# A change to a kernel

A Trainium2 kernel in raw Bass. Each change is traced through the code before it is run; then its result is given, and at the end why.

## The inputs

From the reference program:

~~~python
D_MODEL = 1024
BATCH = 1
SEQ = 512
DEPTH = 2
ROPE_THETA = 500000.0
NORM_EPS = 1e-6
Q_BLOCK = 128
NEG_INF = -1e30
MLA_HEADS = 8
MLA_Q_RANK = 256
MLA_KV_RANK = 128
MLA_NOPE_DIM = 64
MLA_ROPE_DIM = 32
MLA_V_DIM = 64
MLA_QK_DIM = MLA_NOPE_DIM + MLA_ROPE_DIM
NSA_HEADS = 8
NSA_KV_HEADS = 2
NSA_GROUP = NSA_HEADS // NSA_KV_HEADS
NSA_HEAD_DIM = 64
NSA_ROT_DIM = NSA_HEAD_DIM // 4
NSA_BRANCHES = 3
CMP_LEN = 32
CMP_STRIDE = 16
CMP_HIDDEN = 128
SLC_LEN = 64
SLC_TOPK = 16
WINDOW = 512
FORCE_SCORE = 1e6
D_MIX = MLA_HEADS * MLA_V_DIM + NSA_HEADS * NSA_HEAD_DIM
D_FF = 2816
CONV_WIDTH = 3
IN_SPLITS = (MLA_Q_RANK, MLA_KV_RANK, MLA_ROPE_DIM, NSA_HEADS * NSA_HEAD_DIM,
             NSA_BRANCHES * 2 * NSA_KV_HEADS * NSA_HEAD_DIM, NSA_HEADS * NSA_BRANCHES)
IN_COLS = sum(IN_SPLITS)
SPLIT_POINTS = tuple(int(v) for v in np.cumsum(IN_SPLITS)[:-1])
kernel_name = 'hybrid_mla_nsa_convffn'
_drawn_inputs = setup_inputs
def setup_inputs(seed: int = 0) -> dict:
    key = jax.random.key(seed)
    ks = jax.random.split(key, 20)
    def nrm(k, shape, scale):
        return jax.random.normal(k, shape, jnp.float32) * scale
    return {
        'x': nrm(ks[0], (BATCH, SEQ, D_MODEL), 1.0),
        'attn_norm': 1.0 + nrm(ks[1], (DEPTH, D_MODEL), 0.02),
        'w_in': nrm(ks[2], (DEPTH, D_MODEL, IN_COLS), D_MODEL ** -0.5),
        'mla_q_norm': 1.0 + nrm(ks[3], (DEPTH, MLA_Q_RANK), 0.02),
        'mla_kv_norm': 1.0 + nrm(ks[4], (DEPTH, MLA_KV_RANK), 0.02),
        'mla_w_uq': nrm(ks[5], (DEPTH, MLA_Q_RANK, MLA_HEADS * MLA_QK_DIM), MLA_Q_RANK ** -0.5),
        'mla_w_ukv': nrm(ks[6], (DEPTH, MLA_KV_RANK, MLA_HEADS * (MLA_NOPE_DIM + MLA_V_DIM)), MLA_KV_RANK ** -0.5),
        'nsa_gate_bias': nrm(ks[7], (DEPTH, NSA_HEADS * NSA_BRANCHES), 0.02),
        'nsa_cmp_pos': nrm(ks[8], (DEPTH, 2, CMP_LEN, NSA_HEAD_DIM), 0.1),
        'nsa_cmp_w1': nrm(ks[9], (DEPTH, 2, CMP_LEN * NSA_HEAD_DIM, CMP_HIDDEN), (CMP_LEN * NSA_HEAD_DIM) ** -0.5),
        'nsa_cmp_b1': nrm(ks[10], (DEPTH, 2, CMP_HIDDEN), 0.02),
        'nsa_cmp_w2': nrm(ks[11], (DEPTH, 2, CMP_HIDDEN, NSA_HEAD_DIM), CMP_HIDDEN ** -0.5),
        'w_out': nrm(ks[12], (DEPTH, D_MIX, D_MODEL), D_MIX ** -0.5),
        'ffn_norm': 1.0 + nrm(ks[13], (DEPTH, D_MODEL), 0.02),
        'ffn_w_up': nrm(ks[14], (DEPTH, D_MODEL, 2 * D_FF), D_MODEL ** -0.5),
        'ffn_conv_w': nrm(ks[15], (DEPTH, CONV_WIDTH, 2 * D_FF), CONV_WIDTH ** -0.5),
        'ffn_conv_b': nrm(ks[16], (DEPTH, 2 * D_FF), 0.02),
        'ffn_w_down': nrm(ks[17], (DEPTH, D_FF, D_MODEL), D_FF ** -0.5),
        'final_norm': 1.0 + nrm(ks[18], (D_MODEL,), 0.02),
    }
def setup_inputs(seed=0):
    import zlib
    import numpy as np
    out = dict(_drawn_inputs(seed))
    spreads = {}
    factors = {'attn_norm': 6.397,
     'mla_q_norm': 8.0,
     'mla_kv_norm': 8.0,
     'nsa_gate_bias': 8.0,
     'nsa_cmp_b1': 8.0,
     'ffn_conv_b': 2.718,
     'final_norm': 8.37,
     'ffn_norm': 3.126}
    for name, (base, spread) in spreads.items():
        noise = np.random.default_rng([zlib.crc32(name.encode()), seed]).standard_normal(out[name].shape)
        drawn = base * np.exp(spread * noise) if base else spread * noise
        out[name] = __import__('jax').numpy.asarray(drawn.astype(out[name].dtype))
    for name, factor in factors.items():
        out[name] = (out[name] * factor).astype(out[name].dtype)
    return out
~~~

## The kernel

This version passes the check below. Parts that the changes do not touch are left out, as marked.

~~~python
from contextlib import ExitStack
import numpy as np
import concourse.bass as bass
from concourse import mybir
F32 = mybir.dt.float32
F32R = mybir.dt.float32r
BF16 = mybir.dt.bfloat16
ALU = mybir.AluOpType
ACT = mybir.ActivationFunctionType
AX = mybir.AxisListType.X
P = 128
D = 1024
S = 512
L = 2
T = S // P
# ... lines 16 to 19 left out
H = 8
QR, KVR, ROPE, NOPE, VD = 256, 128, 32, 64, 64
# ... lines 22 to 25 left out
BR = 3
# ... lines 27 to 31 left out
FT = DFF // P
# ... lines 33 to 39 left out
HALF = D // 2
# ... lines 41 to 52 left out
C_TAP, C_CB = 0, TAPS * 2 * FT
# ... lines 54 to 56 left out
SLOTS = 4
POS_WIN = 2
POS_UKV = POS_WIN + CH * KD // 2
# ... lines 60 to 68 left out
RAW_POS = [p for p in range(POS_WIN, POS_END) if not POS_CMP + 4 <= p < POS_WOUT]
# ... lines 70 to 80 left out
PER_LAYER = {
    "x_done": 2 * T, "sd_done": 2 * T, "hn_done": 2 * T, "tp_done": 4 * T, "hh_done": 4 * T,
    "hl_done": 4 * T,
    "hi_done": len(SPLIT_POS), "lo_done": len(SPLIT_POS), "split_used": len(USED_POS), "cmp_used": 4,
# ... lines 85 to 89 left out
    "sc_done": U, "max_done": U, "exp_done": U, "p_done": U, "t_done": U, "pt_done": U, "pv_done": U // 2,
    "oh_done": H, "ol_done": H,
    "k_twice": G, "it_tp": NI, "it_act": NI, "it_dve": NI,
    "pos_ready": 1, "kcz_ready": 1, "hid_out": 1, "hid_tp": 1, "hid_in": 1, "gelu_in": 1, "gelu_exp": 1, "hid_ready": 1, "kvc_acc": 1, "kch_done": 1,
    "kvc_ready": 1, "cs_acc": G, "cs_out": G, "cs_back": 2, "cs_in": 2, "cs_max": 1, "cs_factor": 1,
    "cs_sub": 1, "cs_exp": 1, "pc_done": 1, "pc_tp": G, "pct_ready": G,
# ... lines 96 to 102 stand in the diff
    return sum(p <= pos for p in positions)
def before_in_slot(pos):
    same = [p for p in RAW_POS if p % SLOTS == pos % SLOTS]
    earlier = [p for p in same if p < pos]
    return (0, earlier[-1]) if earlier else (-1, same[-1])
def split_before_in_slot(pos):
# ... lines 109 to 111 left out
def rope_tables(dim):
    inv = (np.float32(THETA) ** (-np.arange(0, dim, 2, dtype=np.float32) / np.float32(dim))).astype(np.float32)
    ang = np.arange(S, dtype=np.float32)[:, None] * inv[None, :]
    return np.cos(ang).astype(np.float32), np.sin(ang).astype(np.float32)
def shape_constants():
# ... lines 117 to 121 left out
    table = np.concatenate([np.ones((NOPE, S)), np.concatenate([c, c], 1).T, np.concatenate([-s, s], 1).T], 0)
# ... lines 123 to 148 left out
def hybrid_layers(nc, a, out):
    with ExitStack() as ctx:
        def sb(name, shape, dt=F32, scope=ctx):
            return scope.enter_context(nc.sbuf_tensor(name, shape, dt))
        x = sb("x", [P, T, D])
        under = ExitStack()
        kst = []
        for name in ("k_operand", "v_operand"):
            sb(name + "_below", [P, KD - 2, S], F32, under)
            kst.append(sb(name, [P, MT, CMP_COLS], F32, under))
        under.close()
        ht_hi = sb("ht_hi", [P, KD, S], F32R)
        ht_lo = sb("ht_lo", [P, KD, S], F32R)
# ... lines 162 to 164 left out
        probs = sb("probs", [P, 3, 2, S])
# ... lines 166 to 170 left out
        table = sb("table", [P, S])
# ... lines 172 to 178 left out
        eps = sb("eps", [P, 1])
        ms = sb("ms", [P, T])
        sd = sb("sd", [P, T])
        rstd = sb("rstd", [P, T])
        lat_ms = sb("lat_ms", [P, 2 * T])
        lat_sd = sb("lat_sd", [P, 2 * T])
# ... lines 185 to 201 left out
        qs = sb("qs", [P, 8, S], F32R, sparse)
        ks = sb("ks", [P, 8, S], F32R, sparse)
        sparse.close()
        qm = sb("qm", [P, 8, S], F32, attn)
        km = sb("km", [P, 8, S], F32, attn)
        vm = sb("vm", [P, T, H * VD], F32, attn)
        attn.close()
        ffn = ExitStack()
        g_all = sb("g_all", [P, FT, S], F32, ffn)
        g_hi = sb("g_hi", [P, 2, S], F32R, ffn)
        g_lo = sb("g_lo", [P, 2, S], F32R, ffn)
        conv = sb("conv", [P, 2, 2, S], F32, ffn)
        silu = sb("silu", [P, 2, S], F32, ffn)
        ffn.close()
# ... lines 216 to 221 stand in the diff
        hid_rows = kpe_t[:, 0, :, :].rearrange("p t n -> p (t n)")
        hid_flat = hid[:, :, :, :].rearrange("p a g c -> p (a g c)")
        gelu_t = tmp_pool[:, :, :, :].rearrange("p a h c -> p (a h c)")[:, 0:2 * G * NCP]
        scp = vm[:, 0:2, :].rearrange("p a (t h c) -> p (a t) h c", t=T // 2, h=H)
        sc3 = scp.rearrange("p t h c -> p (t h) c")
        def st(n):
            return cstat[:, n, :, :].rearrange("p t h -> p (t h)")
        def wide(n):
            return st(n).unsqueeze(2).broadcast_to([P, T * H, NCP])
        cs_t = [b[:, MT // 2:MT, :].rearrange("p m c -> p (m c)") for b in kst]
        pct = vm[:, 2:4, :]
        ps = ctx.enter_context(nc.psum_tensor("ps", [P, 8, S], F32))
        def sem(name):
            return ctx.enter_context(nc.semaphore(name))
        x_done = sem("x_done")
        sd_done = sem("sd_done")
        hn_done = sem("hn_done")
# ... lines 239 to 242 left out
        lo_done = sem("lo_done")
        split_used = sem("split_used")
# ... lines 245 to 305 left out
        gh_done = sem("gh_done")
        gl_done = sem("gl_done")
        out_acc = sem("out_acc")
        pj = [pj_act, pj_dve]
        raw_loaded = [sem(f"raw_loaded{s}") for s in range(SLOTS)]
        x_loaded = [sem(f"x_loaded{t}") for t in range(T)]
        ident_loaded = sem("ident_loaded")
        const_loaded = sem("const_loaded")
# ... lines 314 to 319 stand in the diff
        dve_chain = ctx.enter_context(nc.semaphore("dve_chain"))
        pool_chain = ctx.enter_context(nc.semaphore("pool_chain"))
        def settle(eng):
            eng.sem_inc(settled, 1)
        block = ctx.enter_context(nc.Block())
        consts = [(causal, "c_causal"), (table, "c_table"), (rope, "c_rope"),
                  (cmask, "c_cmask"), (rowok, "c_rowok")]
        SMALL = 9
        def wslot(buf, pos, shape):
            n = int(np.prod(shape))
            v = buf[:, pos % SLOTS, 0:n]
# ... lines 331 to 339 stand in the diff
                    sp.wait_ge(cmp_used, at(cmp_used, l, nth(CMP_POS, prev)))
# ... lines 341 to 349 stand in the diff
                        kp = KP_LAST[n] if c == CH - 1 else n
                        load(l, POS_WIN + c * KD // 2 + n, w_in[:, 2 * kp:2 * kp + 2, c * CW:(c + 1) * CW], [2, CW])
                load(l, POS_UKV, a["mla_w_ukv"][bass.ds(l, 1), :, :].rearrange("o p n -> (o p) n"), [H * 2 * NOPE])
                uq = a["mla_w_uq"][bass.ds(l, 1), :, :].rearrange("o (k p) n -> p (o k) n", p=P)
                for k in range(2):
                    load(l, POS_UQ + k, uq[:, k, :], [H * QK])
                w1 = a["nsa_cmp_w1"][bass.ds(l, 1), :, :, :].rearrange("o a (m p) n -> p (o a m) n", p=P)
# ... lines 357 to 359 left out
                w_out = a["w_out"][bass.ds(l, 1), :, :].rearrange("o (k p) n -> p (o k) n", p=P)
                for k in range(KD):
                    load(l, POS_WOUT + k, w_out[:, k, :], [D])
                up = a["ffn_w_up"][bass.ds(l, 1), :, :].rearrange("o (k p) n -> p (o k) n", p=P)
                def load_up(f, pos, turn):
                    for uv in range(2):
                        load(l, pos + uv, up[:, :, bass.ds(f * P + uv * DFF, P)], [KD, P], turn)
                load_up(0, POS_UP, 0)
                load_up(1, POS_UP + 2, 0)
                with sp.Fori(1, FT // 2) as j:
                    for e in range(2):
                        load_up(2 * j + e, POS_UP + SLOTS + 2 * e, (j - 1) * SLOTS)
                down = a["ffn_w_down"][bass.ds(l, 1), :, :].rearrange("o (k p) n -> (o k) p n", p=P)
                with sp.Fori(0, FT // SLOTS) as j:
                    for e in range(SLOTS):
                        load(l, POS_DOWN + e, down[bass.ds(SLOTS * j + e, 1), :, :].rearrange("k p n -> (k p) n"),
                             [D], j * SLOTS)
                for k in range(FT // SLOTS * SLOTS, FT):
                    load(l, POS_DOWN + k, down[k, :, :], [D])
            for t in range(T):
                sp.wait_ge(hn_done, at(hn_done, L, t + 1))
                sp.dma_start(out[0, t * P:(t + 1) * P, :], hn[:, t % 2, :]).then_inc(out_done[t % 2], 16)
            for slot in out_done:
                sp.wait_ge(slot, 16 * T // 2)
# ... lines 384 to 387 left out
        def split(l, pos, turn=0):
            return at(lo_done, l, nth(SPLIT_POS, pos) + turn)
        def used(l, pos, turn=0):
            return at(split_used, l, nth(USED_POS, pos) + turn)
# ... lines 392 to 405 left out
        def split_hi(act, l, pos, turn=0, turns=0):
            act.wait_ge(raw_loaded[(pos) % SLOTS], landed(l, pos, turns))
            back, prev = split_before_in_slot(pos)
            if prev in MLA_POS:
                act.wait_ge(qk_acc, at(qk_acc, l, 3 * H // 2))
            else:
                act.wait_ge(split_used, at(split_used, l, back * len(USED_POS) + nth(USED_POS, prev) + turn))
            for d, r, (d0, d1), (r0, r1) in pieces_map(pos):
                last = nc.scalar.activation(d(w_hi)[:, :, d0:d1], r(raw)[:, :, r0:r1], ACT.Copy)
            last.then_inc(hi_done, 1)
        def split_lo(dve, l, pos, turn=0):
            dve.wait_ge(hi_done, at(hi_done, l, nth(SPLIT_POS, pos) + turn))
            for d, r, (d0, d1), (r0, r1) in pieces_map(pos):
                last = nc.vector.tensor_tensor(d(w_lo)[:, :, d0:d1], r(raw)[:, :, r0:r1],
                                               d(w_hi)[:, :, d0:d1].bitcast(F32), ALU.subtract)
            last.then_inc(lo_done, 1)
# ... lines 422 to 437 left out
        def score_banks(u):
            n = (unit(u)[0] + 1) * P
            if u >= U_MLA and 2 * n <= S:
# ... lines 441 to 443 left out
        def _(pool):
            ch = Steps(2 * (T + T * BR) + 3)
            tt = nc.gpsimd.tensor_tensor
            def rotate(t, v, heads):
                c = rope[:, t, 0:ROT].unsqueeze(1).broadcast_to([P, heads, ROT])
                s = rope[:, t, ROT:2 * ROT].rearrange("p (a b) -> p a b", a=2).unsqueeze(1)\
                    .broadcast_to([P, heads, 2, ROT // 2])
                m0, m1 = tmp_pool[:, 0, 0:heads, :], tmp_pool[:, 1, 0:heads, :]
                tt(m0, v, c, ALU.mult)
                swapped = v.rearrange("p h (a b) -> p h a b", a=2)[:, :, ::-1, :]
# ... lines 454 to 464 stand in the diff
                    .then_inc(small_loaded, 16)
                pool.dma_start(gate_b[:, :], bd(a["nsa_gate_bias"][bass.ds(l, 1), :], H * BR)).then_inc(small_loaded, 16)
                w2 = a["nsa_cmp_w2"][bass.ds(l, 1), :, :, :].rearrange("o a p n -> p (o a) n")
                pool.dma_start(cmp_w2[:, 0, :], w2[:, 0, :]).then_inc(small_loaded, 16)
                pool.dma_start(cmp_w2[:, 1:3, :], w2).then_inc(small_loaded, 16)
                pool.dma_start(rows[0:2 * FT, 0:TAPS, :], a["ffn_conv_w"][bass.ds(l, 1), :, :]
                               .rearrange("o a (f p) -> f (o a) p", p=P)).then_inc(small_loaded, 16)
                pool.dma_start(rows[0:2 * FT, TAPS, :], a["ffn_conv_b"][bass.ds(l, 1), :]
                               .rearrange("o (f p) -> (o f) p", p=P)).then_inc(small_loaded, 16)
                pool.dma_start(rows[0:2 * MT, TAPS + 1, :].rearrange("m (j d) -> m j d", d=HD),
                               a["nsa_cmp_pos"][bass.ds(l, 1), :, :, :]
                               .rearrange("o a (m j) d -> (o a m) j d", j=2)).then_inc(small_loaded, 16)
                pool.dma_start(rows[0:2, TAPS + 2, :], a["nsa_cmp_b1"][bass.ds(l, 1), :, :]
# ... lines 478 to 480 left out
                tt(gate_e[:, :, :], proj[:, :, COL_GATE:COLS],
                   gate_b[:, :].unsqueeze(1).broadcast_to([P, T, H * BR]), ALU.add).then_inc(gate_in, 1)
                for t in range(T):
                    last = rotate(t, proj[:, t, COL_Q:COL_KV].rearrange("p (h d) -> p h d", h=H)[:, :, 0:ROT], H)
                    last.then_inc(pool_chain, 1)
                    pool.wait_ge(pool_chain, ch.next())
                pool.sem_inc(q_roped, 1)
                for t in range(T):
                    for b in range(BR):
# ... lines 490 to 492 left out
                        pool.wait_ge(pool_chain, ch.next())
                pool.sem_inc(k_roped, 1)
                for kv in range(2):
                    pos = cols[:, C_POS + kv * MT:C_POS + (kv + 1) * MT].unsqueeze(2).broadcast_to([P, MT, 2])
# ... lines 497 to 499 left out
                settle(pool)
                tt(gelu_t, hid_flat, hid_flat, ALU.mult).then_inc(pool_chain, 1)
                pool.wait_ge(pool_chain, ch.next())
                settle(pool)
                nc.gpsimd.tensor_scalar(gelu_t, gelu_t, 0.044715, 1.0, ALU.mult, ALU.add).then_inc(pool_chain, 1)
                pool.wait_ge(pool_chain, ch.next())
                tt(gelu_t, gelu_t, hid_flat, ALU.mult).then_inc(pool_chain, 1)
                pool.wait_ge(pool_chain, ch.next())
                settle(pool)
                nc.gpsimd.tensor_scalar(gelu_t, gelu_t, -50.0, None, ALU.max).then_inc(gelu_in, 1)
                pool.wait_ge(cmp_used, at(cmp_used, l, 4))
                settle(pool)
# ... lines 512 to 514 left out
                def twice(g):
                    pool.wait_ge(it_dve, at(it_dve, l, ITEMS.index(("k", g)) + 1))
                    settle(pool)
# ... lines 518 to 527 left out
                tt(sc3, sc3, wide(1), ALU.mult).then_inc(pc_done, 1)
                pool.wait_ge(pc_done, at(pc_done, l, 1))
                twice(1)
                pool.wait_ge(t_done, at(t_done, l, U))
                settle(pool)
                pool.dma_start(norm_g[:, :], a["ffn_norm"][bass.ds(l, 1), :].broadcast_to([P, D])).then_inc(g_loaded, 16)
                ch.end_layer("pool")
            pool.wait_ge(hn_done, at(hn_done, L, 0))
            pool.dma_start(norm_g[:, :], a["final_norm"].rearrange("(o d) -> o d", o=1).broadcast_to([P, D]))\
# ... lines 537 to 543 stand in the diff
            activate = nc.scalar.activation
            def norm_stats(l, w, t):
                act.wait_ge(x_done, at(x_done, l, w * T + t + 1))
                activate(ps[:, 2 * t:2 * t + 2, :], x[:, t, :].rearrange("p (a n) -> p a n", a=2), ACT.Square,
                                 scale=D ** -0.5, accum_out=ms[:, t:t + 1]).then_inc(act_chain, 1)
                act.wait_ge(act_chain, ch.next())
                activate(sd[:, t:t + 1], ms[:, t:t + 1], ACT.Sqrt, bias=eps[:, :]).then_inc(sd_done, 1)
            def norm_hi(l, w, t):
                for b in range(2):
                    act.wait_ge(tp_done, at(tp_done, l, 2 * (w * T + t) + b + 1))
                    activate(ht_hi[:, 4 * b:4 * b + 4, t * P:(t + 1) * P],
# ... lines 555 to 574 stand in the diff
                        activate(proj[:, t, c * CW:(c + 1) * CW], ps[:, 4 * (c % 2) + t, 0:CW], ACT.Copy)\
                            .then_inc(pj_act, 1)
                def win_splits(c):
                    for kp in range(KD // 2):
                        split_hi(act, l, POS_WIN + c * KD // 2 + kp)
                win_splits(1)
# ... lines 581 to 583 left out
                for t in range(T):
                    activate(ps[:, t, 0:QR], proj[:, t, 0:QR], ACT.Square, scale=QR ** -0.5,
                             accum_out=lat_ms[:, 2 * t:2 * t + 1])
                    last = activate(ps[:, t, QR:QR + KVR], proj[:, t, QR:QR + KVR], ACT.Square, scale=KVR ** -0.5,
                                    accum_out=lat_ms[:, 2 * t + 1:2 * t + 2])
                last.then_inc(act_chain, 1)
                act.wait_ge(act_chain, ch.next())
                activate(lat_sd[:, :], lat_ms[:, :], ACT.Sqrt, bias=eps[:, :]).then_inc(lat_sq, 1)
# ... lines 592 to 594 left out
                split_hi(act, l, POS_UKV)
                evac_chunk(2)
                split_hi(act, l, POS_UQ)
                for n in range(3):
                    act.wait_ge(lat_tp, at(lat_tp, l, n + 1))
                    activate(ht_hi[:, LAT + n, :], ps[:, n, :], ACT.Copy).then_inc(lat_hi, 1)
                act.wait_ge(lat_tp, at(lat_tp, l, 4))
                for n in range(4):
                    last = activate(km[NOPE:P, 2 * n, :], ps[0:2 * ROPE, 3, :], ACT.Copy)
                last.then_inc(lat_hi, 1)
                split_hi(act, l, POS_UQ + 1)
                evac_chunk(3)
                def k_rows(pair, bank):
                    act.wait_ge(qk_acc, at(qk_acc, l, 3 * pair + 2))
                    for e in range(2):
                        last = activate(km[0:NOPE, 4 * (pair % 2) + 2 * e, :], ps[e * NOPE:(e + 1) * NOPE, bank, :], ACT.Copy)
                    last.then_inc(k_ready, 1)
                k_rows(0, 1)
                for n in range(T):
                    t = T - 1 - n
                    act.wait_ge(v_acc, at(v_acc, l, n + 1))
                    activate(vm[:, t, :], ps[:, 4 + t, :], ACT.Copy).then_inc(v_ready, 1)
                def exps(u):
# ... lines 618 to 622 left out
                    for s in range(2):
                        last = activate(probs[:, u % 3, s, 0:n], sc[:, s, :], ACT.Exp,
                                        bias=nmax[:, u % 4, s:s + 1], accum_out=rsum[:, u % 4, s:s + 1])
                    last.then_inc(exp_done, 1)
                def evac_pt(u):
# ... lines 628 to 632 left out
                    activate(pt_half(u)[:, :, 0:b, q:q + P], ps[:, 4:6, 0:n].rearrange("p a (b q) -> p a b q", q=P),
                             ACT.Copy).then_inc(pt_done, 1)
                def evac_out(pair, bank):
                    act.wait_ge(pv_done, at(pv_done, l, pair_done(pair)))
                    activate(ht_hi[:, pair, :], ps[:, bank, :], ACT.Copy).then_inc(oh_done, 1)
# ... lines 638 to 652 left out
                for s in range(U + LAG):
# ... lines 654 to 660 left out
                    if s == 2:
                        act.wait_ge(gate_in, at(gate_in, l, 1))
                        activate(gates[:, :, :], gate_e[:, :, :], ACT.Exp, scale=-1.0).then_inc(gate_exp, 1)
# ... lines 664 to 672 left out
                    if s == HID_STEP:
                        act.wait_ge(cmp_used, at(cmp_used, l, 4))
                        activate(hid_rows, ps[:, 7, 0:CHID], ACT.Copy).then_inc(hid_out, 1)
                    if s == HIDT_STEP + 1:
                        act.wait_ge(gelu_in, at(gelu_in, l, 1))
                        activate(gelu_t, gelu_t, ACT.Exp, scale=-2.0 * (2.0 / np.pi) ** 0.5).then_inc(gelu_exp, 1)
# ... lines 679 to 683 left out
                    if s in CS_STEP:
                        g = CS_STEP.index(s)
                        act.wait_ge(cs_acc, at(cs_acc, l, g + 1))
                        activate(cs_t[g], ps[:, 7, :], ACT.Copy).then_inc(cs_out, 1)
                    if s == CS_MAX_STEP + 1:
                        act.wait_ge(cs_sub, at(cs_sub, l, 1))
                        activate(scp, scp, ACT.Exp).then_inc(cs_exp, 1)
                    if s in PC_STEP:
                        g = PC_STEP.index(s)
                        act.wait_ge(pc_tp, at(pc_tp, l, g + 1))
                        activate(pct[:, g, :], ps[:, 7, :], ACT.Copy).then_inc(pct_ready, 1)
# ... lines 695 to 704 left out
                norm_stats(l, 1, 3)
                norm_hi(l, 1, 2)
                split_hi(act, l, POS_UP + 1)
                norm_hi(l, 1, 3)
                split_hi(act, l, POS_UP + 2)
                split_hi(act, l, POS_UP + 3)
                def up_tail(f, fl, pos_turn):
                    for uv in range(2):
                        act.wait_ge(split_used, used(l, POS_UP + 2 * fl + uv, pos_turn))
                        tap = cols[:, bass.ds(C_TAP + 2 * 2 * FT + f + uv * FT, 1)]
                        bias = cols[:, bass.ds(C_CB + f + uv * FT, 1)]
                        activate(conv[:, fl, uv, :], ps[:, 4 * fl + uv, :], ACT.Identity, bias=bias, scale=tap)\
                            .then_inc(t0_done, 1)
                    act.wait_ge(conv_done, at(conv_done, l, pos_turn // 2 + fl + 1))
                    activate(silu[:, fl, :], conv[:, fl, 0, :], ACT.Silu).then_inc(silu_done, 1)
                with act.Fori(0, FT // 2 - 1) as j:
                    for e in range(2):
                        up_tail(2 * j + e, e, 4 * j)
                        for uv in range(2):
                            p = 2 * e + uv
                            split_hi(act, l, POS_UP + SLOTS + p, SLOTS * j, j)
                def g_split_hi(k, n, turn=0):
                    act.wait_ge(g_done, at(g_done, l, min(n + 1, FT) + turn))
                    if n >= 2:
                        act.wait_ge(split_used, used(l, POS_DOWN + n - 2, turn))
                    activate(g_hi[:, n % 2, :].unsqueeze(1), g_all[:, bass.ds(k, 1), :], ACT.Copy)\
# ... lines 731 to 733 left out
                for e in range(2):
                    up_tail(FT - 2 + e, e, 2 * (FT - 2))
                    for uv in range(2):
                        split_hi(act, l, POS_DOWN + 2 * e + uv)
                for n in range(SLOTS):
                    g_split_hi(n + 2, n + 2)
                    split_hi(act, l, POS_DOWN + SLOTS + n)
                with act.Fori(0, DOWN_TURNS) as j:
                    for e in range(SLOTS):
                        g_split_hi(SLOTS * j + SLOTS + e + 2, SLOTS + e + 2, SLOTS * j)
                        split_hi(act, l, POS_DOWN + 2 * SLOTS + e, SLOTS * j, j)
                for n in range(SLOTS * (DOWN_TURNS + 1), FT - 2):
                    g_split_hi(n + 2, n + 2)
                    if n + SLOTS < FT:
                        split_hi(act, l, POS_DOWN + n + SLOTS)
                ch.end_layer("act")
            for t in range(T):
                act.wait_ge(x_done, at(x_done, L, t + 1))
                ins = activate(ps[:, 2 * t:2 * t + 2, :], x[:, t, :].rearrange("p (a n) -> p a n", a=2), ACT.Square,
                               scale=D ** -0.5, accum_out=ms[:, t:t + 1])
                ins.then_inc(act_chain, 1)
                act.wait_ge(act_chain, L * ch.per_layer + t + 1)
                activate(sd[:, t:t + 1], ms[:, t:t + 1], ACT.Sqrt, bias=eps[:, :]).then_inc(sd_done, 1)
        @block.vector
        def _(dve):
            ch = Steps(0)
            v = nc.vector
            tt, stt = v.tensor_tensor, v.scalar_tensor_tensor
            ch.per_layer = 2 * T + 3 + U_MLA + 2 * U_NSA + 6 + FT
            dve.sem_inc(lo_done, CREDIT["lo_done"])
# ... lines 764 to 777 stand in the diff
                        dve.wait_ge(out_done[t % 2], 16 * (t // 2))
                    else:
                        dve.wait_ge(tp_done, at(tp_done, l, 2 * (w * T + t - 2) + 2))
                stt(out=hn[:, t % 2, :], in0=x[:, t, :], scalar=rstd[:, t:t + 1], in1=norm_g[:, :], op0=ALU.mult,
                    op1=ALU.mult).then_inc(hn_done, 1)
            def norm_lo(l, w, t):
                for b in range(2):
                    dve.wait_ge(hh_done, at(hh_done, l, 2 * (w * T + t) + b + 1))
                    r = (slice(None), slice(4 * b, 4 * b + 4), slice(t * P, (t + 1) * P))
# ... lines 787 to 818 stand in the diff
                            dve.wait_ge(win_acc, at(win_acc, l, c * (T - 1) + t + 1))
                        else:
                            dve.wait_ge(split_used, used(l, POS_WIN + (c + 1) * KD // 2 - 1))
                        v.tensor_copy(proj[:, t, c * CW:(c + 1) * CW], ps[:, 4 * (c % 2) + t, 0:CW])\
                            .then_inc(pj_dve, 1)
                def win_splits(c):
                    for kp in range(KD // 2):
                        split_lo(dve, l, POS_WIN + c * KD // 2 + kp)
# ... lines 827 to 836 left out
                tt(kpe_t[:, 0, :, :], kp, rc, ALU.mult)
                tt(kpe_t[:, 1, :, :].rearrange("p t (a b) -> p t a b", a=2),
                           kp.rearrange("p t (a b) -> p t a b", a=2)[:, :, ::-1, :], rs, ALU.mult).then_inc(dve_chain, 1)
                dve.wait_ge(dve_chain, ch.next())
                twice = lambda n: kpe_t[:, n, :, :].unsqueeze(2).broadcast_to([P, T, 2, ROPE])
                tt(kpe_r[:, :, :, :], twice(0), twice(1), ALU.add).then_inc(kpe_ready, 1)
                dve.wait_ge(lat_sq, at(lat_sq, l, 1))
                v.reciprocal(lat_rstd[:, :], lat_sd[:, :]).then_inc(dve_chain, 1)
                dve.wait_ge(dve_chain, ch.next())
                for t in range(T):
                    stt(out=proj[:, t, 0:QR], in0=proj[:, t, 0:QR], scalar=lat_rstd[:, 2 * t:2 * t + 1],
                        in1=lat_g[:, 0:QR], op0=ALU.mult, op1=ALU.mult)
                    last = stt(out=proj[:, t, QR:QR + KVR], in0=proj[:, t, QR:QR + KVR],
                               scalar=lat_rstd[:, 2 * t + 1:2 * t + 2], in1=lat_g[:, QR:QR + KVR], op0=ALU.mult,
                               op1=ALU.mult)
# ... lines 852 to 857 left out
                split_lo(dve, l, POS_UKV)
                evac_chunk(2)
                split_lo(dve, l, POS_UQ)
# ... lines 861 to 864 left out
                split_lo(dve, l, POS_UQ + 1)
                evac_chunk(3)
                def q_rows(n, bank):
                    dve.wait_ge(qk_acc, at(qk_acc, l, 3 * (n // 2) + (1, 3)[n % 2]))
                    tt(qm[:, 2 * (n % 4), :], ps[:, bank, :], table[:, :], ALU.mult).then_inc(q_ready, 1)
# ... lines 870 to 876 left out
                def scale_probs(u):
# ... lines 878 to 880 left out
                    dve.wait_ge(dve_chain, ch.next())
                    r = rinv
                    if u >= U_MLA:
                        i, pair, branch = unit(u)
                        c = BR * 2 * (pair - H // 2) + 1 + branch
                        tt(rgate[:, u % 4, :], rinv[:, u % 4, :], gates[:, i, c:c + BR + 1:BR],
                           ALU.mult).then_inc(dve_chain, 1)
                        dve.wait_ge(dve_chain, ch.next())
# ... lines 889 to 914 left out
                def cs_mask(b):
                    t2 = slice(b * T // 2, (b + 1) * T // 2)
                    dve.wait_ge(cs_back, at(cs_back, l, b + 1))
                    tt(scp[:, t2, :, :], ps[:, 7, :].rearrange("p (t h c) -> p t h c", t=T // 2, h=H),
                       cmask[:, t2, :].unsqueeze(2).broadcast_to([P, T // 2, H, NCP]), ALU.add).then_inc(cs_in, 1)
# ... lines 920 to 922 left out
                def cs_scale():
                    dve.wait_ge(cs_exp, at(cs_exp, l, 1))
                    v.tensor_reduce(st(1), sc3, AX, ALU.add).then_inc(dve_chain, 1)
                    dve.wait_ge(dve_chain, ch.next())
                    v.reciprocal(st(2), st(1)).then_inc(dve_chain, 1)
                    dve.wait_ge(dve_chain, ch.next())
                    tt(cstat[:, 0, :, :], cstat[:, 2, :, :], gates[:, :, 0:H * BR:BR], ALU.mult).then_inc(dve_chain, 1)
                    dve.wait_ge(dve_chain, ch.next())
                    tt(cstat[:, 1, :, :], cstat[:, 0, :, :],
                       rowok[:, :].unsqueeze(2).broadcast_to([P, T, H]), ALU.mult).then_inc(cs_factor, 1)
                for s in range(U + LAG):
# ... lines 934 to 937 left out
                    if s == HIDT_STEP + 1:
# ... lines 939 to 941 left out
                        dve.wait_ge(dve_chain, ch.next())
# ... lines 943 to 948 left out
                    if s == HIDT_STEP + 2:
                        dve.wait_ge(gelu_exp, at(gelu_exp, l, 1))
                        v.tensor_scalar(gelu_t, gelu_t, 1.0, None, ALU.add).then_inc(dve_chain, 1)
                        dve.wait_ge(dve_chain, ch.next())
                        v.reciprocal(gelu_t, gelu_t).then_inc(dve_chain, 1)
                        dve.wait_ge(dve_chain, ch.next())
                        tt(hid_flat, hid_flat, gelu_t, ALU.mult).then_inc(hid_ready, 1)
# ... lines 956 to 971 left out
                    if s == 3:
                        dve.wait_ge(gate_exp, at(gate_exp, l, 1))
                        v.tensor_scalar(gates[:, :, :], gates[:, :, :], 1.0, None, ALU.add).then_inc(dve_chain, 1)
                        dve.wait_ge(dve_chain, ch.next())
# ... lines 976 to 997 left out
                split_lo(dve, l, POS_UP + 1)
                norm_lo(l, 1, 3)
                split_lo(dve, l, POS_UP + 2)
                split_lo(dve, l, POS_UP + 3)
                def up_tail(f, fl, turn):
                    for tap in (1, 0):
                        for uv in range(2):
# ... lines 1005 to 1007 left out
                            c = cols[:, bass.ds(C_TAP + tap * 2 * FT + f + uv * FT, 1)]
                            ins = stt(out=conv[:, fl, uv, back:S], in0=ps[:, 4 * fl + uv, 0:S - back], scalar=c,
                                      in1=conv[:, fl, uv, back:S], op0=ALU.mult, op1=ALU.add)
                        if tap == 1:
                            ins.then_inc(dve_chain, 1)
                            dve.wait_ge(dve_chain, ch.next())
# ... lines 1014 to 1016 left out
                    tt(g_all[:, bass.ds(f, 1), :], silu[:, fl, :].unsqueeze(1), conv[:, fl, 1, :].unsqueeze(1),
                       ALU.mult).then_inc(g_done, 1)
                with dve.Fori(0, FT // 2 - 1) as j:
                    ch.loop(j, 2)
                    for e in range(2):
                        up_tail(2 * j + e, e, 4 * j)
                        for uv in range(2):
                            split_lo(dve, l, POS_UP + SLOTS + 2 * e + uv, SLOTS * j)
                    ch.end_loop(FT // 2 - 1, 2)
                def g_split_lo(k, n, turn=0):
                    dve.wait_ge(gh_done, at(gh_done, l, n + 1 + turn))
                    tt(g_lo[:, n % 2, :].unsqueeze(1), g_all[:, bass.ds(k, 1), :],
# ... lines 1029 to 1031 left out
                for e in range(2):
                    up_tail(FT - 2 + e, e, 2 * (FT - 2))
                    for uv in range(2):
                        split_lo(dve, l, POS_DOWN + 2 * e + uv)
                for n in range(SLOTS):
                    g_split_lo(n + 2, n + 2)
                    split_lo(dve, l, POS_DOWN + SLOTS + n)
                with dve.Fori(0, DOWN_TURNS) as j:
                    for e in range(SLOTS):
                        g_split_lo(SLOTS * j + SLOTS + e + 2, SLOTS + e + 2, SLOTS * j)
                        split_lo(dve, l, POS_DOWN + 2 * SLOTS + e, SLOTS * j)
                for n in range(SLOTS * (DOWN_TURNS + 1), FT - 2):
                    g_split_lo(n + 2, n + 2)
                    if n + SLOTS < FT:
                        split_lo(dve, l, POS_DOWN + n + SLOTS)
                ch.end_layer("dve")
            ch.layer(L)
            for t in range(T):
                add_x(L, 0, t)
                norm_rows(L, 0, t, final=True)
        @block.tensor
        def _(pe):
            mm = nc.tensor.matmul
            def mm3(o, lhs, rhs, start, stop):
                mm(o, lhs[0], rhs[0], start=start, stop=False)
# ... lines 1057 to 1062 stand in the diff
                pe.wait_ge(hn_done, at(hn_done, l, w * T + t + 1))
                for b in range(2):
                    for k in range(4):
# ... lines 1066 to 1072 stand in the diff
                    for kp in range(KD // 2):
                        if t == 0:
                            pe.wait_ge(lo_done, split(l, POS_WIN + kp))
                        w = [wslot(b, POS_WIN + kp, [2, CW]) for b in (w_hi, w_lo)]
                        for kk in range(2):
                            k = 2 * kp + kk
                            last = mm3(ps[:, t, 0:CW], [ht_hi[:, k, tk], ht_lo[:, k, tk]],
                                       [w[0][:, kk, :], w[1][:, kk, :]], k == 0, k == KD - 1)
                        if t == T - 1:
                            last.then_inc(split_used, 1)
# ... lines 1083 to 1090 left out
                def win_piece(c, n):
                    pos = POS_WIN + c * KD // 2 + n
                    kp = KP_LAST[n] if c == CH - 1 else n
                    pe.wait_ge(lo_done, split(l, pos))
# ... lines 1095 to 1106 left out
                    last.then_inc(split_used, 1)
# ... lines 1108 to 1112 left out
                settle(pe)
# ... lines 1114 to 1153 left out
                pe.wait_ge(lo_done, split(l, POS_UQ + 1))
# ... lines 1155 to 1276 left out
                for s in range(U + LAG):
# ... lines 1278 to 1289 left out
                    if s in (U + 1, U + 2):
                        pe.wait_ge(exp_done, at(exp_done, l, U))
                        pe.wait_ge(lo_done, split(l, POS_WOUT))
# ... lines 1293 to 1387 left out
                for k in range(KD - SLOTS):
                    pe.wait_ge(lo_done, split(l, POS_WOUT + k))
# ... lines 1390 to 1393 left out
                    last.then_inc(split_used, 1)
                for t in range(T):
                    for k in range(KD - SLOTS, KD):
                        if t == 0:
                            pe.wait_ge(lo_done, split(l, POS_WOUT + k))
                        last = project_out(t, k % SLOTS, [ht_hi[:, k, :], ht_lo[:, k, :]], False, k == KD - 1)
                        if t == T - 1:
                            last.then_inc(split_used, 1)
                    if t < T - 1:
                        last.then_inc(out_acc, 1)
# ... lines 1404 to 1412 left out
                pe.wait_ge(lo_done, split(l, POS_UP))
# ... lines 1414 to 1416 left out
                pe.wait_ge(lo_done, split(l, POS_UP + 1))
# ... lines 1418 to 1420 left out
                up_half(POS_UP, 0, 0, slice(two, S)).then_inc(split_used, 1)
                up_half(POS_UP + 1, 1, 0, slice(three, S)).then_inc(split_used, 1)
                for uv in range(2):
                    pe.wait_ge(lo_done, split(l, POS_UP + 2 + uv))
                    up_half(POS_UP + 2 + uv, 4 + uv, 0).then_inc(split_used, 1)
                with pe.Fori(0, FT // 2 - 1) as j:
                    for e in range(2):
                        pe.wait_ge(g_done, at(g_done, l, e + 1 + 2 * j))
                        for uv in range(2):
                            pos = POS_UP + SLOTS + 2 * e + uv
                            pe.wait_ge(lo_done, split(l, pos, SLOTS * j))
                            up_half(pos, 4 * e + uv, SLOTS * j).then_inc(split_used, 1)
                g_pair = [[g_hi[:, slot, :], g_lo[:, slot, :]] for slot in range(2)]
                def down_ready(n, turn=0):
                    pe.wait_ge(lo_done, split(l, POS_DOWN + n, turn))
# ... lines 1436 to 1443 left out
                last.then_inc(split_used, 1)
                for k in range(1, SLOTS):
# ... lines 1446 to 1448 left out
                    last.then_inc(split_used, 1)
                with pe.Fori(0, FT // SLOTS - 1) as j:
                    for e in range(SLOTS):
# ... lines 1452 to 1454 left out
                        last.then_inc(split_used, 1)
                for t, k in [(0, FT - 2), (1, FT - 2), (0, FT - 1), (1, FT - 1),
# ... lines 1457 to 1460 left out
                    if t == T - 1:
                        last.then_inc(split_used, 1)
                    elif k == FT - 1:
                        last.then_inc(out_acc, 1)
# ... lines 1465 to 1482 left out
~~~

## The check

Each version is built for the chip and then run in the instruction-level simulator with its race detector on. The run must end, and the outputs must be finite and agree with the reference within bounds. A version can fail by a data race, a semaphore race, a deadlock, NaN or inf, wrong values, a read of memory that it has not written, or a refusal by the build. The simulator fills memory that was never written with NaN and refuses most reads of bytes that still belong to an earlier tile.

## Change 1, to the kernel above

~~~diff
--- before.py
+++ after.py
@@ -96,7 +96,7 @@
     "t0_done": 2 * FT, "conv_done": FT, "silu_done": FT, "g_done": FT,
     "gh_done": FT, "gl_done": FT, "out_acc": 2 * (T - 1),
 }
-CREDIT = {"out_acc": T - 1, "hn_done": 1, "lo_done": SLOTS, "split_used": SLOTS}
+CREDIT = {"x_done": -T, "out_acc": T - 1, "hn_done": 1, "lo_done": SLOTS, "split_used": SLOTS}
 def at(s, l, n):
     return l * PER_LAYER[s.name] + (n + CREDIT.get(s.name, 0))
 def nth(positions, pos):
@@ -216,6 +216,9 @@
         rows = pts[0][:, 0, :, :].rearrange("p a (b c) -> p (a b) c", c=P)
         hn = probs[:, 0:2, :, :].rearrange("p s a n -> p s (a n)")
         norm_g = probs[:, 2, :, :].rearrange("p a n -> p (a n)")
+        ones = vm[0:1, 0, 0:P]
+        gain_row = vm[0:1, 1:3, :].rearrange("p a n -> p (a n)")
+        qm_flat = qm.rearrange("p a n -> p (a n)")
         KCZ = 2 * P - NCP
         kcz_hi, kcz_lo = [b[:, KD - 2, 0:G * KCZ].rearrange("p (g c) -> p g c", g=G) for b in (ht_hi, ht_lo)]
         kc_hi, kc_lo = [b[:, :, P - NCP:P] for b in (kcz_hi, kcz_lo)]
@@ -314,6 +317,9 @@
         g_loaded = sem("g_loaded")
         small_loaded = sem("small_loaded")
         const_ready = sem("const_ready")
+        gain_spread = sem("gain_spread")
+        gain_ready = sem("gain_ready")
+        first_ms = sem("first_ms")
         settled = sem("settled")
         out_done = [sem(f"out_done{i}") for i in range(2)]
         act_chain = ctx.enter_context(nc.semaphore("act_chain"))
@@ -331,9 +337,7 @@
             return v.rearrange("p (a b) -> p a b", b=shape[-1]) if len(shape) == 2 else v
         @block.sync
         def _(sp):
-            def load_x(t):
-                sp.dma_start(x[:, t, :], a["x"][0, t * P:(t + 1) * P, :]).then_inc(x_loaded[t], 16)
-            load_x(0)
+            sp.dma_start(x[:, 0, :], a["x"][0, 0:P, :]).then_inc(x_loaded[0], 16)
             def load(l, pos, src, shape, turn=0):
                 back, prev = before_in_slot(pos)
                 if prev in CMP_POS:
@@ -341,9 +345,7 @@
                 else:
                     sp.wait_ge(lo_done, at(lo_done, l, back * len(SPLIT_POS) + nth(SPLIT_POS, prev) + turn))
                 sp.dma_start(wslot(raw, pos, shape), src).then_inc(raw_loaded[pos % SLOTS], 16)
-            for t in range(1, T):
-                load_x(t)
-            with sp.Fori(0, L) as l:
+            for l in range(L):
                 w_in = a["w_in"][bass.ds(l, 1), :, :].rearrange("o (k p) n -> p (o k) n", p=P)
                 for c in range(CH):
                     for n in range(KD // 2):
@@ -454,11 +456,15 @@
                 tt(m1.rearrange("p h (a b) -> p h a b", a=2), swapped, s, ALU.mult).then_inc(pool_chain, 1)
                 pool.wait_ge(pool_chain, ch.next())
                 return tt(v, m0, m1, ALU.add)
-            with pool.Fori(0, L) as l:
+            for l in range(L):
                 ch.layer(l)
-                pool.wait_ge(hn_done, at(hn_done, l, 0))
+                if l > 0:
+                    pool.wait_ge(hn_done, at(hn_done, l, 0))
+                    settle(pool)
+                    pool.dma_start(norm_g[:, :], a["attn_norm"][bass.ds(l, 1), :].broadcast_to([P, D]))\
+                        .then_inc(g_loaded, 16)
+                pool.wait_ge(hn_done, at(hn_done, l, T - 1))
                 settle(pool)
-                pool.dma_start(norm_g[:, :], a["attn_norm"][bass.ds(l, 1), :].broadcast_to([P, D])).then_inc(g_loaded, 16)
                 bd = lambda v, n: v.broadcast_to([P, n])
                 pool.dma_start(lat_g[:, 0:QR], bd(a["mla_q_norm"][bass.ds(l, 1), :], QR)).then_inc(small_loaded, 16)
                 pool.dma_start(lat_g[:, QR:QR + KVR], bd(a["mla_kv_norm"][bass.ds(l, 1), :], KVR))\
@@ -537,7 +543,10 @@
                 .then_inc(g_loaded, 16)
         @block.scalar
         def _(act):
+            act.dma_start(gain_row[:, :], a["attn_norm"][0:1, :]).then_inc(g_loaded, 16)
             act.dma_start(ident[:, :], a["c_ident"]).then_inc(ident_loaded, 16)
+            for t in range(1, T):
+                act.dma_start(x[:, t, :], a["x"][0, t * P:(t + 1) * P, :]).then_inc(x_loaded[t], 16)
             for tile, name in consts:
                 act.dma_start(tile[tuple(slice(None) for _ in tile.shape)], a[name]).then_inc(const_loaded, 16)
             ch = Steps(2 * T + 1)
@@ -555,20 +564,42 @@
                              ps[:, 2 * t + b, :].rearrange("p (k n) -> p k n", k=4), ACT.Copy)\
                         .then_inc(hh_done, 1)
             act.wait_ge(const_ready, 3)
-            with act.Fori(0, L) as l:
+            act.sem_inc(act_chain, T)
+            activate(lat_sd[:, 0:1], eps[:, :], ACT.Sqrt)
+            act.wait_ge(gain_spread, 1)
+            activate(norm_g.rearrange("p (a n) -> p a n", a=2), ps[:, 6:8, :], ACT.Copy).then_inc(gain_ready, 1)
+            def first_root(t):
+                act.wait_ge(first_ms, t + 1)
+                activate(sd[:, t:t + 1], ms[:, t:t + 1], ACT.Sqrt, bias=eps[:, :]).then_inc(sd_done, 1)
+            for l in range(L):
                 ch.layer(l)
-                norm_stats(l, 0, 0)
-                norm_stats(l, 0, 1)
-                split_hi(act, l, POS_WIN + 0)
-                norm_hi(l, 0, 0)
-                split_hi(act, l, POS_WIN + 1)
-                norm_stats(l, 0, 2)
-                split_hi(act, l, POS_WIN + 2)
-                norm_hi(l, 0, 1)
-                split_hi(act, l, POS_WIN + 3)
-                norm_stats(l, 0, 3)
-                norm_hi(l, 0, 2)
-                norm_hi(l, 0, 3)
+                if l == 0:
+                    ch.n = T
+                    first_root(0)
+                    split_hi(act, l, POS_WIN + 0)
+                    first_root(1)
+                    norm_hi(l, 0, 0)
+                    split_hi(act, l, POS_WIN + 1)
+                    first_root(2)
+                    split_hi(act, l, POS_WIN + 2)
+                    norm_hi(l, 0, 1)
+                    split_hi(act, l, POS_WIN + 3)
+                    first_root(3)
+                    norm_hi(l, 0, 2)
+                    norm_hi(l, 0, 3)
+                else:
+                    norm_stats(l, 0, 0)
+                    norm_stats(l, 0, 1)
+                    split_hi(act, l, POS_WIN + 0)
+                    norm_hi(l, 0, 0)
+                    split_hi(act, l, POS_WIN + 1)
+                    norm_stats(l, 0, 2)
+                    split_hi(act, l, POS_WIN + 2)
+                    norm_hi(l, 0, 1)
+                    split_hi(act, l, POS_WIN + 3)
+                    norm_stats(l, 0, 3)
+                    norm_hi(l, 0, 2)
+                    norm_hi(l, 0, 3)
                 def evac_chunk(c):
                     for t in range(0, T, 2):
                         act.wait_ge(win_acc, at(win_acc, l, c * (T - 1) + t + 1))
@@ -764,14 +795,16 @@
             dve.sem_inc(hn_done, CREDIT["hn_done"])
             v.memset(hid[:, :, :, :], 0.0).then_inc(const_ready, 1)
             v.memset(eps[:, :], EPS).then_inc(const_ready, 1)
-            v.memset(ps[:, :, :], 0.0).then_inc(const_ready, 1)
+            v.memset(ones[:, :], 1.0).then_inc(const_ready, 1)
             dve.wait_ge(ident_loaded, 16)
             v.tensor_copy(ident_b[:, :], ident[:, :]).then_inc(const_ready, 1)
             def norm_rows(l, w, t, final=False):
                 dve.wait_ge(sd_done, at(sd_done, l, w * T + t + 1))
                 v.reciprocal(rstd[:, t:t + 1], sd[:, t:t + 1]).then_inc(dve_chain, 1)
                 dve.wait_ge(dve_chain, ch.next())
-                if t == 0:
+                if t == 0 and (l, w) == (0, 0):
+                    dve.wait_ge(gain_ready, 1)
+                elif t == 0:
                     dve.wait_ge(g_loaded, (l * 2 + w + 1) * 16)
                 if t >= 2:
                     if final:
@@ -787,32 +820,53 @@
                     tt(ht_lo[r], ps[:, 2 * t + b, :].rearrange("p (k n) -> p k n", k=4), ht_hi[r].bitcast(F32),
                        ALU.subtract).then_inc(hl_done, 1)
             def add_x(l, w, t):
-                if w == 0:
-                    dve.wait_ge(x_loaded[t], 16)
                 if t < T - 1:
                     dve.wait_ge(out_acc, at(out_acc, l, (w - 1) * (T - 1) + t + 1))
                 else:
                     dve.wait_ge(split_used, used(l, POS_UP - 1) if w == 1 else at(split_used, l, 0))
                 xt = x[:, t, :].rearrange("p (a n) -> p a n", a=2)
                 tt(xt, xt, ps[:, 2 * t:2 * t + 2, :], ALU.add).then_inc(x_done, 1)
-            with dve.Fori(0, L) as l:
+            def first_stats(t):
+                dve.wait_ge(x_loaded[t], 16)
+                xt = x[:, t, :]
+                stt(out=qm_flat[:, 0:D], in0=xt, scalar=1.0 / D, in1=xt, op0=ALU.mult, op1=ALU.mult,
+                    accum_out=ms[:, t:t + 1]).then_inc(first_ms, 1)
+            for l in range(L):
                 ch.layer(l)
-                add_x(l, 0, 0)
-                add_x(l, 0, 1)
-                add_x(l, 0, 2)
-                norm_rows(l, 0, 0)
-                norm_rows(l, 0, 1)
-                split_lo(dve, l, POS_WIN + 0)
-                norm_lo(l, 0, 0)
-                split_lo(dve, l, POS_WIN + 1)
-                norm_rows(l, 0, 2)
-                split_lo(dve, l, POS_WIN + 2)
-                split_lo(dve, l, POS_WIN + 3)
-                norm_lo(l, 0, 1)
-                add_x(l, 0, 3)
-                norm_rows(l, 0, 3)
-                norm_lo(l, 0, 2)
-                norm_lo(l, 0, 3)
+                if l == 0:
+                    first_stats(0)
+                    norm_rows(l, 0, 0)
+                    split_lo(dve, l, POS_WIN + 0)
+                    first_stats(1)
+                    norm_lo(l, 0, 0)
+                    split_lo(dve, l, POS_WIN + 1)
+                    norm_rows(l, 0, 1)
+                    split_lo(dve, l, POS_WIN + 2)
+                    first_stats(2)
+                    split_lo(dve, l, POS_WIN + 3)
+                    norm_rows(l, 0, 2)
+                    norm_lo(l, 0, 1)
+                    first_stats(3)
+                    norm_rows(l, 0, 3)
+                    norm_lo(l, 0, 2)
+                    norm_lo(l, 0, 3)
+                else:
+                    add_x(l, 0, 0)
+                    add_x(l, 0, 1)
+                    add_x(l, 0, 2)
+                    norm_rows(l, 0, 0)
+                    norm_rows(l, 0, 1)
+                    split_lo(dve, l, POS_WIN + 0)
+                    norm_lo(l, 0, 0)
+                    split_lo(dve, l, POS_WIN + 1)
+                    norm_rows(l, 0, 2)
+                    split_lo(dve, l, POS_WIN + 2)
+                    split_lo(dve, l, POS_WIN + 3)
+                    norm_lo(l, 0, 1)
+                    add_x(l, 0, 3)
+                    norm_rows(l, 0, 3)
+                    norm_lo(l, 0, 2)
+                    norm_lo(l, 0, 3)
                 def evac_chunk(c):
                     for t in range(1, T, 2):
                         if t < T - 1:
@@ -1057,6 +1111,10 @@
                 mm(o, lhs[0], rhs[1], start=False, stop=False)
                 return mm(o, lhs[1], rhs[0], start=False, stop=stop)
             pe.wait_ge(const_ready, 4)
+            pe.wait_ge(g_loaded, 16)
+            for hf in range(2):
+                last = mm(ps[:, 6 + hf, :], ones[:, :], gain_row[:, hf * S:(hf + 1) * S], start=True, stop=True)
+            last.then_inc(gain_spread, 1)
             pe.sem_inc(out_acc, CREDIT["out_acc"])
             pe.sem_inc(split_used, CREDIT["split_used"])
             def norm_transpose(l, w, t):
@@ -1066,7 +1124,7 @@
                         last = nc.tensor.transpose(ps[:, 2 * t + b, k * P:(k + 1) * P],
                                                    hn[:, t % 2, (4 * b + k) * P:(4 * b + k + 1) * P], ident[:, :])
                     last.then_inc(tp_done, 1)
-            with pe.Fori(0, L) as l:
+            for l in range(L):
                 def win_first(t):
                     pe.wait_ge(hl_done, at(hl_done, l, 2 * t + 2))
                     tk = slice(t * P, (t + 1) * P)
~~~

### Trace

1. The diff, hunk by hunk.
- `CREDIT` gains `"x_done": -T`.
- New views: `ones` and `gain_row` over partition 0 of `vm`, and `qm_flat` over `qm`.
- New semaphores: `gain_spread`, `gain_ready`, `first_ms`.
- sync: only x tile 0 is loaded here, and the layer loop becomes a Python `range`.
- gpsimd: the layer 0 `norm_g` load goes, and a wait on `hn_done` at `T - 1` comes before the small loads.
- scalar, start: DMAs of `gain_row` (`g_loaded`) and x tiles 1 to 3.
- scalar, layer loop: `act_chain` raised by T, a Sqrt into `lat_sd`, a copy of PSUM banks 6 and 7 to `norm_g`, and a layer 0 order using `first_root`.
- vector, start: the memset of `ps` becomes one of `ones`; `norm_rows(0,0,0)` waits `gain_ready`.
- vector, layer loop: `add_x` loses its `x_loaded` wait; `first_stats` and a layer 0 order are added.
- tensor: two matmuls into banks 6 and 7, then the unrolled loop.

2. `x_done` counts. `at(x_done, l, n)` is now `8*l + n - 4`. Layer 0, w=1, t=0 waits 1; layer 1, w=0, t=0 waits 5; the final t=3 waits 32/2 + 4 - 4 = 16. Increments come from `add_x` only: 4 in layer 0, 8 in layer 1, 4 at the end, total 16. The counts agree.

3. The gain broadcast. `act.dma_start(gain_row[:, :], ...)` writes `vm[0:1, 1:3, :]`, 1024 floats. `ones` is `vm[0:1, 0, 0:P]`, set by DVE with a `const_ready` increment. PE waits `const_ready` 4 and `g_loaded` 16, so both operands are written first. With K=1, out is [128, 512] fp32, exactly one bank each, as the PSUM rules of the Trainium skill require. Can the pool's increment meet the `g_loaded` wait instead? The pool's first one in layer 0 is the `ffn_norm` load behind `t_done` at U, long after this PE wait. That closes.

4. Banks 6 and 7. ACT reads them after `gain_spread` 1 and increments `gain_ready`. The next known writer is the transposes of t=3, behind `hn_done` at `at(hn_done, 0, 4)` = 5, which needs DVE past `norm_rows(0,0,0)`, and that passed `dve.wait_ge(gain_ready, 1)`. Ordered.

5. The removed memset of `ps`. Its visible reader was `add_x(0, 0, t)`, which is gone from layer 0. The transposes of t=0..3 fill banks 0 to 7 over all columns and partitions before later full-bank reads. No unwritten read appears in the printed lines.

6. `act_chain`. Layer 0 skips four chain increments; `act.sem_inc(act_chain, T)` with `ch.n = T` stands in for them. The body of `Steps` is left out, but the next printed wait would be T + 1 = 5 after one further increment. Consistent.

7. `first_stats` hazards. Each trip writes `qm_flat[:, 0:D]`. Between trips DVE passes `norm_rows` of the previous tile, whose `sd_done` wait needs ACT's `first_root` of that tile, which needed `first_ms`. So overwrites are ordered. `x` is read after `x_loaded[t]`. Inputs are both SBUF, same partitions. The Trainium skill mentions accumulator outputs; it does not say whether this operation takes `accum_out`.

8. Do the layer 0 orders on ACT and DVE agree? ACT: `first_root(0)`, hi 0, `first_root(1)`, `norm_hi(0)`, hi 1, `first_root(2)`, hi 2, `norm_hi(1)`, hi 3, `first_root(3)`. DVE: stats 0, rows 0, lo 0, stats 1, `norm_lo(0)`, lo 1, rows 1, lo 2, stats 2, lo 3.
- Stats 0 sets `first_ms` = 1; ACT passes `first_root(0)`, `sd_done` = 1.
- ACT runs hi 0, `hi_done` = 1. DVE runs rows 0, then lo 0.
- Stats 1 sets `first_ms` = 2; ACT passes `first_root(1)`, `sd_done` = 2.
- PE transposes tile 0 after `hn_done` 2; ACT runs `norm_hi(0)`, then hi 1 with `hi_done` = 2. DVE runs `norm_lo(0)`, lo 1 and rows 1.

9. The next pair. ACT stands at `first_root(2)`: `act.wait_ge(first_ms, t + 1)`, value 3, current value 2. DVE stands at `split_lo(dve, l, POS_WIN + 2)`: `dve.wait_ge(hi_done, at(hi_done, l, nth(SPLIT_POS, pos) + turn))`. `nth` counts positions up to `pos`; POS_WIN, POS_WIN+1 and POS_WIN+2 are all split, so the value is at least 3, and `CREDIT` has no entry for `hi_done`. Current value is 2.

10. Can anything else break the tie? The third `hi_done` increment comes from `split_hi(act, l, POS_WIN + 2)`, which ACT issues after `first_root(2)`. The third `first_ms` increment comes from `first_stats(2)`, which DVE issues after that `split_lo`. A wait blocks its own engine's stream, and the Trainium skill says ScalarE and VectorE queues are strict FIFO, so neither later instruction can pass. No other printed line increments either semaphore: `hi_done` is raised once per `split_hi`, `first_ms` once per `first_stats`. The cycle is closed. In the old order DVE's third x tile was added before any split, so this cycle did not exist.

11. Remaining places. The pool waits `hn_done` at `at(hn_done, 0, 3)` = 4, the credit plus rows 0, 1, 2. Rows 2 lies after the stuck `split_lo`, so the pool also stops. PE gets at most the second tile's rows and cannot help. The sync loads stall behind `lo_done`.

12. Weighing. The counts, the gain path and the memset removal hold. The ACT/DVE cycle at tile 2 of layer 0 is certain on every schedule and arises before any output. A build refusal of `accum_out` on the vector operation or of `qm.rearrange` remains only a small possibility. Forecast: the kernel hangs with ACT waiting for `first_ms` 3 and DVE waiting for the third `hi_done`.

Verdict before the run: it deadlocks (chance of passing: 2 in 100).

### Result

The version deadlocked.

~~~text
DeadlockException: Deadlock detected!
simulate(): machine quiescent with 45 timeline(s) still parked — deadlock:
  core 0 I-2490: parked on SemWait { wait: SyncWait { sync_type: semaphore, id: 106, ant_name: Some("hi_done"), wait_mode: sem_ge_imm, wait_value: Some(3), wait_reg: None }, receive_overhead_ns: 7 }
  core 0 I-414: parked on SemWait { wait: SyncWait { sync_type: semaphore, id: 102, ant_name: Some("hn_done"), wait_mode: sem_ge_imm, wait_value: Some(4), wait_reg: None }, receive_overhead_ns: 8 }
  core 0 I-4421: parked on SemWait { wait: SyncWait { sync_type: semaphore, id: 107, ant_name: Some("lo_done"), wait_mode: sem_ge_imm, wait_value: Some(7), wait_reg: None }, receive_overhead_ns: 29 }
[cut]
~~~

## Trying a fix

Steps 9 and 10 found this: the parked `hi_done` wait, value 3, is DVE's third `split_lo`. The `hn_done` wait, value 4, is the pool's from step 11. DVE must issue `first_stats(2)` before that split; moving it there preserves ACT's order.

~~~diff
--- before.py
+++ after.py
@@ -842,6 +842,6 @@
                     split_lo(dve, l, POS_WIN + 1)
                     norm_rows(l, 0, 1)
+                    first_stats(2)
                     split_lo(dve, l, POS_WIN + 2)
-                    first_stats(2)
                     split_lo(dve, l, POS_WIN + 3)
                     norm_rows(l, 0, 2)
~~~

After `norm_rows(l, 0, 1)`, `first_stats(2)` raises `first_ms` to 3, so ACT reaches the third `split_hi` before DVE waits for it. The preceding `sd_done` wait still orders the overwrite of `qm_flat`. Tiles 2 and 3 then have no cycle in the printed orders, and no count changes. The remaining risk is what the deadlock hid: the sum in `accum_out`, the removed memset of `ps`, and waits in left-out lines. These look more likely sound than not. Chance of passing: 82 in 100.

The patched version stopped with an error in the simulator.

~~~text
RuntimeError: Attempt to update semaphore #183 g_loaded in software dma but it must start at 0 and instead its value is 16
~~~

### A second try, on top of the first

The first cause was right: the run now gets past the deadlock to a second fault that it hid. The message refuses a software DMA's update of `g_loaded`, which must start at 0 but stands at 16. Change 1 gave that semaphore to `act.dma_start(gain_row[:, :], ...)`, a hardware-queue DMA, which adds the 16. The next DMA on it is the pool's `ffn_norm` load in layer 0, a software DMA. One repair is to leave `g_loaded` to the pool. A semaphore `gain_loaded` does so and keeps the row on ACT's queue. The pool's counts are then 16, 32, 48 and 64, so `norm_rows` must wait for `(l * 2 + w) * 16`. At the other printed places, `x_loaded` is hardware only and `small_loaded` pool only.

~~~diff
--- before.py
+++ after.py
@@ -318,4 +318,5 @@
         small_loaded = sem("small_loaded")
         const_ready = sem("const_ready")
+        gain_loaded = sem("gain_loaded")
         gain_spread = sem("gain_spread")
         gain_ready = sem("gain_ready")
@@ -544,5 +545,5 @@
         @block.scalar
         def _(act):
-            act.dma_start(gain_row[:, :], a["attn_norm"][0:1, :]).then_inc(g_loaded, 16)
+            act.dma_start(gain_row[:, :], a["attn_norm"][0:1, :]).then_inc(gain_loaded, 16)
             act.dma_start(ident[:, :], a["c_ident"]).then_inc(ident_loaded, 16)
             for t in range(1, T):
@@ -806,5 +807,5 @@
                     dve.wait_ge(gain_ready, 1)
                 elif t == 0:
-                    dve.wait_ge(g_loaded, (l * 2 + w + 1) * 16)
+                    dve.wait_ge(g_loaded, (l * 2 + w) * 16)
                 if t >= 2:
                     if final:
@@ -1112,5 +1113,5 @@
                 return mm(o, lhs[1], rhs[0], start=False, stop=stop)
             pe.wait_ge(const_ready, 4)
-            pe.wait_ge(g_loaded, 16)
+            pe.wait_ge(gain_loaded, 16)
             for hf in range(2):
                 last = mm(ps[:, 6 + hf, :], ones[:, :], gain_row[:, hf * S:(hf + 1) * S], start=True, stop=True)
~~~

The first pool DMA now finds `g_loaded` at 0. The waits become 16 for layer 0's second norm, 32 and 48 in layer 1, and 64 at the end, each equal to the pool's loads so far; layer 0's first norm still waits `gain_ready`. One more semaphore is needed, and a left-out wait on `g_loaded` would be off by 16, though none is likely. The rest of layer 1 and the final values are still unproven, a moderate risk. Chance of passing: 85 in 100.

The patched version passed the check.

The pass confirms both edits together; the patched version was not run on a chip. The patch cures both faults and keeps the gain path and the layer 0 statistics of the change. It takes one semaphore more, and keeps the third low split behind the arrival of x tile 2. The cycle could also be broken on ACT, by putting `split_hi(act, l, POS_WIN + 2)` before `first_root(2)`; that split could then run before the tile arrives. The first try says that ACT reaches the third `split_hi` before DVE waits for it. DVE may wait first; what matters is that the increment no longer depends on anything behind that wait. The guess that no left-out line waits on `g_loaded` met no contradiction.

## Why change 1 failed

An engine's program is in order, so an increment behind a blocked wait cannot arrive. The Trainium skill's page on TensorE gives ScalarE and VectorE strict FIFO queues. Before the change, DVE's `add_x(l, 0, 2)`, whose increment ACT's `norm_stats(l, 0, 2)` waits for, stood ahead of its splits. A chip would hang too (not run).

The second rule is in the printed message: a semaphore that a software DMA updates must start at 0 there; the Trainium skill's page on DMA says of any semaphore for DMA that one is dedicated and must be 0 at first DMA use. Several DMAs may share one, as the pool's small loads share `small_loaded`. By its message, the simulator asks for 0 at the software DMA's update of `g_loaded`, although the 16 that it found came from a hardware DMA. What a chip would do there is not shown by these runs. Until the change, only the pool's DMAs raised `g_loaded` in the printed lines.

The trace in hindsight. The forecast of a deadlock was right. Steps 9 and 10 decided it and hold, and step 11 gave the stalls that follow. Step 3 checked the `g_loaded` count but not that the semaphore passes from an ACT DMA to a pool DMA, so step 12's finding that the gain path holds missed a second fault, which the deadlock hid. Step 6 rested on the left-out body of `Steps`. The failing run settles step 12's doubt about a build refusal of `accum_out` or `qm.rearrange`: the kernel was built and simulated. The patched version's pass bears out the values and the removed memset of `ps`.

To carry over. When a change rewrites the issue order of two in-order engines that signal each other through two semaphores, line up both programs tile by tile and check that they never stand at two waits, each needing an increment that the other engine issues only after its own wait. When it moves a DMA to another engine, check also which kinds of DMA then share its semaphore, and the value at which each first finds it.
